# A change to a kernel

A Trainium2 kernel in Tile. Each change is traced through the code before it is run; then its result is given, and at the end why.

## The inputs

From the reference program:

~~~python
D_MODEL = 2048
BATCH = 1
SEQ = 256
DEPTH = 2
MEM_LEN = 256
RET_HEADS = 4
RET_WIDTH = D_MODEL // 4
RET_DV = RET_WIDTH // RET_HEADS
RET_DK = RET_DV
RET_CHUNK = 128
S5_WIDTH = D_MODEL // 4
S5_GROUP = 16
S5_GROUPS = S5_WIDTH // S5_GROUP
S5_STATE = 64
DIFF_WIDTH = D_MODEL // 2
DIFF_HEADS = 8
DIFF_DV = DIFF_WIDTH // DIFF_HEADS
DIFF_DQK = DIFF_DV // 2
Q_BLOCK = 128
REL_BUCKETS = 32
REL_MAX_DIST = 128
X_HEADS = 4
X_HEAD_DIM = 128
X_WIDTH = X_HEADS * X_HEAD_DIM
D_FF = 4 * D_MODEL
EPS = 1e-6
MIX_WIDTH = RET_WIDTH + S5_WIDTH + DIFF_WIDTH
RET_QK_W = RET_HEADS * RET_DK
DIFF_QK_W = DIFF_HEADS * 2 * DIFF_DQK
IN_SIZES = (RET_QK_W, RET_QK_W, RET_WIDTH, RET_WIDTH, S5_WIDTH, DIFF_QK_W, DIFF_QK_W, DIFF_WIDTH)
IN_WIDTH = int(sum(IN_SIZES))
IN_SPLITS = tuple(int(v) for v in np.cumsum(IN_SIZES)[:-1])
kernel_name = 'hybrid_ret_s5_diffattn_block'
~~~

The reference program's inputs, by name, type and shape:

~~~text
x: float32 [1, 256, 2048]
mem: float32 [1, 256, 2048]
positions: int32 [1, 256]
rel_bias: float32 [32, 8]
w_in: float32 [2, 2048, 5632]
w_out: float32 [2, 2048, 2048]
lam_re: float32 [2, 32, 64]
lam_im: float32 [2, 32, 64]
log_dt: float32 [2, 32]
b_re: float32 [2, 32, 64, 16]
b_im: float32 [2, 32, 64, 16]
c_re: float32 [2, 32, 16, 64]
c_im: float32 [2, 32, 16, 64]
d_skip: float32 [2, 512]
w_glu: float32 [2, 512, 512]
lam_q1: float32 [2, 64]
lam_k1: float32 [2, 64]
lam_q2: float32 [2, 64]
lam_k2: float32 [2, 64]
g_subln: float32 [2, 128]
w_xq: float32 [2, 2048, 512]
w_xkv: float32 [2, 2048, 1024]
w_xo: float32 [2, 512, 2048]
w_up: float32 [2, 2048, 8192]
w_down: float32 [2, 8192, 2048]
g_mix_pre: float32 [2, 2048]
g_mix_post: float32 [2, 2048]
g_mem: float32 [2, 2048]
g_x_pre: float32 [2, 2048]
g_x_post: float32 [2, 2048]
g_mlp_pre: float32 [2, 2048]
g_mlp_post: float32 [2, 2048]
~~~

## The kernel

This version passes the check below. Parts that the changes do not touch are left out, as marked.

~~~python
import math
from contextlib import ExitStack
import concourse.bass as bass
import concourse.tile as tile
from concourse import mybir
from concourse._compat import with_exitstack
F32 = mybir.dt.float32
F32R = mybir.dt.float32r
I32 = mybir.dt.int32
BF16 = mybir.dt.bfloat16
AF = mybir.ActivationFunctionType
ALU = mybir.AluOpType
# ... lines 13 to 15 left out
P = 128
D = 2048
S = 256
NK = D // P
L = 2
# ... lines 21 to 23 left out
DKW = 384
C_RQ, C_RK, C_RV, C_RG, C_DV = 0, 1, 2, 3, 4
G_SU, G_DQ, G_DK = 0, 2, 6
def inv_2pi_parts(n, bits=12):
    from fractions import Fraction
    pi = Fraction(31415926535897932384626433832795028841971693993751058209749445923, 10 ** 64)
    r = 1 / (2 * pi)
    out = []
    for _ in range(n):
        e = 0
        while r * Fraction(2) ** e < 2 ** (bits - 1):
# ... lines 35 to 37 left out
        out.append(float(part))
        r -= part
    return out
class Trunk:
    def __init__(self, ctx, tc, ins, out):
        self.ctx, self.tc, self.nc, self.i, self.out = ctx, tc, tc.nc, ins, out
        self.bg = []
# ... lines 45 to 50 stand in the diff
    def nm(self, s):
        self.uid += 1
        return f"{s}_{self.uid}"
    def pool(self, name, bufs=1, space=None, ctx=None, **kw):
        if space is not None:
            kw["space"] = space
        return (ctx or self.ctx).enter_context(self.tc.tile_pool(name=name, bufs=bufs, **kw))
    def sm(self, tag="sm"):
        return self.ps_sm.tile([P, 512], F32, tag="sm", name=self.nm("sm"))
    def tick(self, n=1):
        for _ in range(n):
            while self.bg:
                try:
                    next(self.bg[0])
                    break
                except StopIteration:
                    self.bg.pop(0)
            else:
                return
    def pause(self, n):
        for _ in range(n):
            yield
    def lanes(self, *gens):
        gens = list(gens)
        while gens:
            for g in list(gens):
                if next(g, 0) is not None:
                    gens.remove(g)
                else:
                    yield
    def drain(self, upto=None):
        while self.bg and (upto is None or upto in self.bg):
            self.tick()
    def consts(self):
# ... lines 85 to 95 stand in the diff
        nc.vector.tensor_scalar(m[:, 0:n], ss, scale, EPS, ALU.mult, ALU.add)
        nc.gpsimd.tensor_tensor(out=out, in0=m[:, 0:n], in1=self.mhalf[:, 0:n], op=ALU.pow)
    def square_sum(self, src, accum, n=512):
        j = self.tmp.tile([P, 512], BF16, tag="junk", name=self.nm("junk"), bufs=1)
        self.nc.scalar.activation(j[:, 0:n], src, AF.Square, accum_out=accum)
    def split_act(self, hi, lo, src):
        self.nc.scalar.copy(out=hi, in_=src)
        self.nc.vector.tensor_tensor(out=lo, in0=src, in1=hi.bitcast(F32), op=ALU.subtract)
    def plan(self):
# ... lines 105 to 111 stand in the diff
                for g in groups + [G_DQ + 2 * half, G_DQ + 2 * half + 1, G_DK + 2 * half, G_DK + 2 * half + 1]:
                    yield from chunk("w_inb", g, range(4))
                yield from chunk("w_ina", C_DV + half, range(8))
            for ks in (self.KO, self.KD):
                for c in range(2):
                    yield from chunk("w_out", c, ks)
# ... lines 118 to 130 left out
    def fetch(self):
        key = next(self.todo, None)
        if key is None:
            return
        src = self.i[key[0]]
        for k in key[1]:
# ... lines 137 to 148 stand in the diff
            n = len(self.have)
            self.fetch()
            if len(self.have) == n:
                break
        key, hi, lo = self.have.pop(0)
        assert key == (name, idx), (key, name, idx)
        return hi, lo
    def T8(self, slot, shape, dt=F32R, name="t"):
# ... lines 157 to 164 stand in the diff
            self.nc.vector.scalar_tensor_tensor(out=hT[j][:, q, 1, ts_], in0=src[:, q, :], scalar=g, in1=hi.bitcast(F32), op0=ALU.mult, op1=ALU.subtract)
# ... lines 166 to 174 stand in the diff
        ps = self.sm()
        for q in range(4):
            nc.tensor.transpose(ps[:, q * P:(q + 1) * P], src[:, q * P:(q + 1) * P], self.ident)
        ts_ = slice(t * P, (t + 1) * P)
        self.scale_split(hT, j, ts_, ps.rearrange("p (a b) -> p a b", a=4), gcol)
    def after(self, dst, src):
# ... lines 181 to 194 stand in the diff
        yield from par
    def x_stat(self, t):
        ss = self.tmp.tile([P, 4], F32, tag="tiny", name=self.nm("ss"), bufs=8)
        for j in range(4):
            self.square_sum(self.x[:, t, j * 512:(j + 1) * 512], ss[:, j:j + 1])
        return self.total_rstd(ss)
    def total_rstd(self, ss):
        tot = self.tmp.tile([P, 4], F32, tag="tiny", name=self.nm("tot"), bufs=8)
        self.nc.vector.tensor_reduce(out=tot[:, 0:1], in_=ss, axis=AX.X, op=ALU.add)
        r = self.tmp.tile([P, 1], F32, tag="rs", name=self.nm("rs"), bufs=8)
        self.rstd(r, tot[:, 0:1], 1.0 / D, 1)
        return r
    def mm_A(self, a, lhs, kp, w, t, first, last):
        hi, lo = w
        for kk in range(2):
            h = lhs(2 * kp + kk)
            xh, xl = h[:, 0, t * P:(t + 1) * P], h[:, 1, t * P:(t + 1) * P]
            self.nc.tensor.matmul(a, lhsT=xh, rhs=hi[:, kk, :], start=first and kk == 0, stop=False)
            self.nc.tensor.matmul(a, lhsT=xh, rhs=lo[:, kk, :], start=False, stop=False)
            self.nc.tensor.matmul(a, lhsT=xl, rhs=hi[:, kk, :], start=False, stop=last and kk == 1)
    def acc2(self):
        return self.ps_acc.tile([P, 2, 512], F32, tag="acc", name=self.nm("acc"))
    def proj_A(self, lhs, nk, wap, c, sink, arg=None, kps=None, lag=(0, 0)):
        acc = self.acc2()
        kps = kps or list(range(nk // 2))
        n = len(kps)
        ws = {}
        def do(t, p):
            if self.first is not None and p % 2 == 0 and next(self.first, 0) is not None:
                self.first = None
            if p not in ws:
                ws[p] = self.wpiece(*wap, c, kps[p])
            self.mm_A(acc[:, t, :], lhs, kps[p], ws[p], t, p == 0, p == n - 1)
        l0, l1 = lag
        order = []
        p1 = 0
        for p in range(n):
            order.append((0, p))
            behind = l0 if p < n // 2 else l1
            while p1 <= p - behind:
                order.append((1, p1))
                p1 += 1
        for t, p in order:
            do(t, p)
            if t == 0:
                self.tick(self.nt)
        if l1:
            sink(acc, arg, 0, 1)
        for p in range(p1, n):
            do(1, p)
        if l1:
# ... lines 246 to 251 stand in the diff
        ws = []
        for kp in range(nk // 4):
            w = self.wpiece(*wap, c, kp)
            if split:
                self.mm_Bt(acc, rhs, kp, w, 0, kp == 0, kp == nk // 4 - 1)
                ws.append(w)
            else:
                hi, lo = w
                if halves:
                    for t in range(2):
                        self.mm_Bh(acc[:, t, :], rhs, kp, hi, lo, slice(t * P, (t + 1) * P), kp == 0, kp == nk // 4 - 1)
                    self.tick(self.nt)
                    continue
                for kk in range(4):
                    k = 4 * kp + kk
                    h = rhs(k)
                    for t in range(2):
                        a, cs = acc[:, t, 0:S], slice(t * P, (t + 1) * P)
                        nc.tensor.matmul(a, lhsT=hi[:, kk, cs], rhs=h[:, 0, :], start=(k == 0), stop=False)
                        nc.tensor.matmul(a, lhsT=hi[:, kk, cs], rhs=h[:, 1, :], start=False, stop=False)
                        nc.tensor.matmul(a, lhsT=lo[:, kk, cs], rhs=h[:, 0, :], start=False, stop=(k == nk - 1))
            self.tick(self.nt)
        for kp, w in enumerate(ws):
            self.mm_Bt(acc, rhs, kp, w, 1, kp == 0, kp == nk // 4 - 1)
        if split or halves:
            lo = self.tmp.tile([P, 2, S], F32, tag="f512", name=self.nm("ul"), bufs=2)
            nc.scalar.copy(out=lo, in_=acc[:, :, S:2 * S])
            s = self.tmp.tile([P, 2, S], F32, tag="b512", name=self.nm("us"), bufs=2)
            nc.vector.tensor_tensor(out=s, in0=acc[:, :, 0:S], in1=lo, op=ALU.add)
# ... lines 281 to 283 left out
    def mm_Bh(self, a, rhs, kp, hi, lo, cs, first, last):
        nc = self.nc
        turned = cs.start > 0 and not first
        for wide in ((False, True) if turned else (True, False)):
            for kk in range(4):
                h = rhs(4 * kp + kk)
                if wide:
                    nc.tensor.matmul(a, lhsT=hi[:, kk, cs], rhs=h, start=first and kk == 0, stop=last and turned and kk == 3)
                else:
                    nc.tensor.matmul(a[:, 0:S], lhsT=lo[:, kk, cs], rhs=h[:, 0, :], start=False, stop=last and not turned and kk == 3)
    def mm_Bt(self, acc, rhs, kp, w, tt, first, last):
        nc = self.nc
        hi, lo = w
        for kk in range(4):
            h = rhs(4 * kp + kk)[:, :, tt * P:(tt + 1) * P]
            for t in range(2):
# ... lines 300 to 306 stand in the diff
        t, ah, al, acc, f = (wk(F32) for _ in range(5))
        ii = wk(I32)
        v.tensor_scalar(t, ang, 4097.0, None, ALU.mult)
        v.tensor_tensor(out=f, in0=t, in1=ang, op=ALU.subtract)
        v.tensor_tensor(out=ah, in0=t, in1=f, op=ALU.subtract)
        v.tensor_tensor(out=al, in0=ang, in1=ah, op=ALU.subtract)
        v.tensor_scalar(acc, al, c[3], None, ALU.mult)
        for a, cc in ((ah, c[4]), (al, c[2]), (ah, c[3])):
            v.scalar_tensor_tensor(out=acc, in0=a, scalar=cc, in1=acc, op0=ALU.mult, op1=ALU.add)
        for a, cc in ((al, c[1]), (ah, c[2]), (al, c[0]), (ah, c[1]), (ah, c[0])):
            v.tensor_scalar(ii, a, cc, None, ALU.mult)
            v.scalar_tensor_tensor(out=f, in0=a, scalar=cc, in1=ii, op0=ALU.mult, op1=ALU.subtract)
            v.tensor_tensor(out=acc, in0=acc, in1=f, op=ALU.add)
        v.tensor_copy(ii, acc)
        v.tensor_tensor(out=f, in0=acc, in1=ii, op=ALU.subtract)
        v.scalar_tensor_tensor(out=t, in0=f, scalar=0.5, in1=f, op0=ALU.is_gt, op1=ALU.subtract)
# ... lines 323 to 330 stand in the diff
        v.tensor_scalar(x, a, -87.0, 88.0, ALU.max, ALU.min)
        v.tensor_scalar(k, x, 1.4426950408889634, None, ALU.mult)
        v.scalar_tensor_tensor(out=r, in0=k, scalar=-0.693359375, in1=x, op0=ALU.mult, op1=ALU.add)
        v.scalar_tensor_tensor(out=r, in0=k, scalar=2.12194440e-4, in1=r, op0=ALU.mult, op1=ALU.add)
        cs = [1.0 / math.factorial(n) for n in range(10)]
        v.tensor_scalar(p, r, cs[9], None, ALU.mult)
        for n in range(8, 0, -1):
            v.scalar_tensor_tensor(out=p, in0=p, scalar=cs[n], in1=r, op0=ALU.add, op1=ALU.mult)
        v.tensor_scalar(k, k, 127.0, 8388608.0, ALU.add, ALU.mult)
        v.scalar_tensor_tensor(out=out, in0=p, scalar=1.0, in1=k.bitcast(F32), op0=ALU.add, op1=ALU.mult)
    def params(self):
        nc, i, cp = self.nc, self.i, self.cp
        v = nc.vector
        sc = self.T8(6, [P, 2048], F32, "par")
        used = [0]
        class Scratch:
            def tile(_, shape, dt, name=None):
                n = 1
                for s_ in shape[1:]:
                    n *= s_
                a = sc[:, used[0]:used[0] + n]
                used[0] += n
                if dt != F32:
                    a = a.bitcast(dt)
                if len(shape) > 2:
                    names = "abcd"[:len(shape) - 1]
                    a = a.rearrange(f"p ({' '.join(names)}) -> p {' '.join(names)}", **{names[k]: shape[k + 1] for k in range(len(names))})
                return a
        wp = Scratch()
        if True:
            pt = wp.tile([P, PT_N], F32)
# ... lines 362 to 367 stand in the diff
            dt_ = cp.tile([P, 2, 32], F32, name="tabd")
            self.tabd = dt_
            for r in range(2):
                v.tensor_tensor(out=dt_[:, r].rearrange("p (g h) -> p g h", g=4), in0=part("tab")[:, 8 * r:8 * r + 8].unsqueeze(1).to_broadcast([P, 4, 8]),
# ... lines 372 to 434 stand in the diff
            v.reciprocal(out=den, in_=den)
            v.tensor_scalar(nr, pr[:, 1, :], -1.0, None, ALU.add)
            ni = pi[:, 1, :]
            self.fz = cp.tile([P, 2, 32], F32, name="fz")
            v.tensor_tensor(out=t1, in0=nr, in1=lr, op=ALU.mult)
            v.tensor_tensor(out=t2, in0=ni, in1=li, op=ALU.mult)
            v.tensor_tensor(out=t1, in0=t1, in1=t2, op=ALU.add)
            v.tensor_tensor(out=self.fz[:, 0, :], in0=t1, in1=den, op=ALU.mult)
            v.tensor_tensor(out=t1, in0=ni, in1=lr, op=ALU.mult)
            v.tensor_tensor(out=t2, in0=nr, in1=li, op=ALU.mult)
            v.tensor_tensor(out=t1, in0=t1, in1=t2, op=ALU.subtract)
            v.tensor_tensor(out=self.fz[:, 1, :], in0=t1, in1=den, op=ALU.mult)
            self.lam = cp.tile([P, L], F32, name="lam")
            lv = part("lam").rearrange("p (a x) -> p a x", a=4)
            pr4 = self.tmp.tile([P, 2, L, 64], F32, tag="b512", name="lamp", bufs=2)
            for k in range(2):
                v.tensor_tensor(out=pr4[:, k].rearrange("p l d -> p (l d)"), in0=lv[:, 2 * k, :], in1=lv[:, 2 * k + 1, :], op=ALU.mult)
            sd = wp.tile([P, 2, L], F32, name="lams")
            v.tensor_reduce(out=sd, in_=pr4, axis=AX.X, op=ALU.add)
            ed = wp.tile([P, 2, L], F32, name="lame")
            nc.scalar.activation(ed, sd, AF.Exp)
            v.tensor_tensor(out=self.lam, in0=ed[:, 0, :], in1=ed[:, 1, :], op=ALU.subtract)
            for l in range(L):
                v.tensor_scalar(self.lam[:, l:l + 1], self.lam[:, l:l + 1], 0.8 - 0.6 * math.exp(-0.3 * l), -1.0, ALU.add, ALU.mult)
# ... lines 459 to 461 left out
    def s5_bufs(self, l):
        if l == 0:
            return [self.T8(4, [P, 2048], F32, "ws"), self.T8(5, [P, 2048], F32, "ws"), self.ws2]
        return [self.s5w.tile([P, 2048], F32, name=self.nm("ws")), self.s5w.tile([P, 2048], F32, name=self.nm("ws")), self.s5w.tile([P, 1664], F32, name=self.nm("ws"))]
    def s5_setup(self, l, gate=None):
        nc, i = self.nc, self.i
        v = nc.vector
        bufs = self.s5_bufs(l)
# ... lines 470 to 488 left out
        tb = take(0, 0, 2, 16, 64) if l else self.T8(6, [P, 2, 16, 64], F32, "rt")
# ... lines 490 to 604 left out
    def su_sink(self, acc, arg):
        dst, f = arg
# ... lines 607 to 618 left out
    def s5_main(self, l, st):
# ... lines 620 to 628 left out
        def parts(u):
# ... lines 630 to 667 left out
        def emit(u):
            _, _, toe, cou = parts(u)
# ... lines 670 to 677 left out
            t1 = p.tile([P, 128], F32, tag="gl", name=self.nm("gl"), bufs=2)
            nc.scalar.activation(t1, y, AF.Square)
            v.tensor_scalar(t1, t1, 0.044715, 1.0, ALU.mult, ALU.add)
            t2 = p.tile([P, 128], F32, tag="gl", name=self.nm("gl"), bufs=2)
# ... lines 682 to 695 left out
        wg = self.tp.tile([P, 2, 4, 256], F32, tag="KV", name=self.nm("wg"), bufs=1)
# ... lines 697 to 710 left out
        for c in range(2):
            raw = wg[:, c]
            hl = self.T8(4 + c, [P, 2, 4, 256], F32R, "gw")
            hi, lo = hl[:, 0], hl[:, 1]
# ... lines 715 to 731 left out
    def t5(self):
# ... lines 733 to 737 left out
        cp = self.cp
        th = self.misc[:, 1:2]
        posk, posq = self.ipk[:, 0:256], self.ipk[:, 320:322]
        tb = cp.tile([P, 3, 32], BF16, name="tabs")
# ... lines 742 to 747 left out
        kv = self.tp.tile([P, 2048], F32, tag="KV", name="t5b", bufs=1)
        d = kv[:, 0:DKW].bitcast(I32)
        blocks = ((0, 0, 128, 0), (1, 128, 256, 4096))
        for t, k0, w, _ in blocks:
            nc.gpsimd.tensor_tensor(out=d[:, k0:k0 + w], in0=posq[:, t:t + 1].to_broadcast([P, w]), in1=posk[:, 0:w], op=ALU.subtract)
        near = kv[:, 512:512 + DKW // 2].bitcast(BF16)
# ... lines 754 to 798 left out
        ps = self.sm()
        for q in range(4):
            nc.tensor.transpose(ps[:, q * P:(q + 1) * P], st[:, q * P:(q + 1) * P], self.ident)
        nc.scalar.copy(out=dst[:, :, t * P:(t + 1) * P], in_=ps.rearrange("p (a b) -> p a b", a=4))
    def diff_heads(self, l, srcs, yds):
# ... lines 804 to 808 left out
        def probs(hh):
            bias = p.tile([P, DKW], F32, tag="bias", name=self.nm("bias"), bufs=2)
            nc.gpsimd.dma_start(out=bias, in_=self.biasd[hh])
            e = es[hh] = p.tile([P, 2, DKW], F32, tag="e", name=self.nm("e"), bufs=2)
            nm = p.tile([P, 2, 2], F32, tag="nm", name=self.nm("nm"), bufs=3)
            sm = p.tile([P, 2, 2], F32, tag="smx", name=self.nm("smx"), bufs=3)
# ... lines 815 to 871 left out
    def rope(self, acc, dst, t0=0, t1=2):
        nc = self.nc
        outs = []
        v = nc.vector
        for t in range(2):
            a = self.tmp.tile([P, 8, 64], F32, tag="b512", name=self.nm("ra"), bufs=2)
            b = self.tmp.tile([P, 8, 64], F32, tag="b512", name=self.nm("rb"), bufs=2)
            src = acc[:, t, :].rearrange("p (a b) -> p a b", a=8)
# ... lines 880 to 892 left out
    def ret_heads(self, l, qT, kT, rv, rg, st):
# ... lines 894 to 906 left out
        def apply(h):
            pt = pts.pop(h)
            hs = slice(h * P, h * P + P)
# ... lines 910 to 919 left out
        for t in range(2):
# ... lines 921 to 926 left out
            for h in range(4):
                hs = slice(h * P, h * P + P)
                v.scalar_tensor_tensor(out=o[:, hs], in0=po[t][:, hs], scalar=r[:, h:h + 1], in1=rg[:, t, hs], op0=ALU.mult, op1=ALU.mult)
            yield
            ps = self.sm()
            for h in range(4):
                nc.tensor.transpose(ps[:, h * P:(h + 1) * P], o[:, h * P:(h + 1) * P], self.ident)
            ts_ = slice(t * P, (t + 1) * P)
            self.split_act(yr[:, :, 0, ts_], yr[:, :, 1, ts_], ps.rearrange("p (a b) -> p a b", a=4))
    def silu(self, acc, dst, t0=0, t1=2):
        nc = self.nc
# ... lines 938 to 944 stand in the diff
        c, = arg
        nc = self.nc
        for t in range(t0, t1):
            self.square_sum(acc[:, t, :], self.yss[:, t, c:c + 1])
        cs = slice(c * 512, (c + 1) * 512)
        nc.vector.tensor_tensor(out=self.y[:, t0:t1, cs], in0=acc[:, t0:t1, :], in1=self.gpost[:, cs].unsqueeze(1).to_broadcast([P, t1 - t0, 512]), op=ALU.mult)
    def begin_post(self, gname, l):
        self.y = self.yp.tile([P, 2, D], F32, tag="y", name=self.nm("y"))
        self.gpost = self.yp.tile([P, D], F32, tag="gp", name=self.nm("gp"))
        self.nc.sync.dma_start(out=self.gpost, in_=self.i[gname][l:l + 1, :].to_broadcast([P, D]))
        self.yss = self.tmp.tile([P, 2, 4], F32, tag="yss", name=self.nm("yss"), bufs=2)
    def residual(self, t, rfix=None):
        nc = self.nc
        v = nc.vector
        if rfix is None:
            r = self.total_rstd(self.yss[:, t, :])
        else:
            r2 = self.tmp.tile([P, 1], F32, tag="rs", name=self.nm("r2"), bufs=8)
            v.tensor_tensor(out=r2, in0=rfix, in1=rfix, op=ALU.mult)
            r4 = self.tmp.tile([P, 1], F32, tag="rs", name=self.nm("r4"), bufs=8)
            v.tensor_scalar(r4, r2, r2, 1.0 / D, ALU.mult, ALU.mult)
            tot = self.tmp.tile([P, 4], F32, tag="tiny", name=self.nm("tot"), bufs=8)
            v.tensor_reduce(out=tot[:, 0:1], in_=self.yss[:, t, :], axis=AX.X, op=ALU.add)
            r = self.tmp.tile([P, 1], F32, tag="rs", name=self.nm("rs"), bufs=8)
            self.rstd(r, tot[:, 0:1], r4, 1)
            v.tensor_tensor(out=r, in0=r, in1=r2, op=ALU.mult)
        for j in range(4):
            cs = slice(j * 512, (j + 1) * 512)
            v.scalar_tensor_tensor(out=self.x[:, t, cs], in0=self.y[:, t, cs], scalar=r, in1=self.x[:, t, cs], op0=ALU.mult, op1=ALU.add)
            yield j
    def residual_then_T(self, hT, gcol, rfix=None, late=False):
        rs = []
        for t in range(2):
            with self.tc.high_priority(offset=1000):
# ... lines 979 to 984 left out
        ss = self.tmp.tile([P, 4], F32, tag="tiny", name=self.nm("ss"), bufs=8)
# ... lines 986 to 992 left out
        ones = self.tmp.tile([P, 2, P], F32, tag="b512", name=self.nm("ones"), bufs=2)
        nc.vector.memset(ones[:, 0, :], 1.0)
        ps = self.sm()
# ... lines 996 to 998 left out
        nc.scalar.copy(out=dst, in_=ps[:, 0:S])
    def mem_stat(self):
        nc = self.nc
        self.rmem = self.cp.tile([P, 2], F32, name="rmem")
        for t in range(2):
            ss = self.tmp.tile([P, 4], F32, tag="tiny", name=self.nm("ss"), bufs=8)
            m = self.tp.tile([P, 2048], F32, tag="KV", name=self.nm("mem"), bufs=1)
            self.after(m[:, 0:1], self.rv0)
            nc.gpsimd.dma_start(out=m, in_=self.i["mem"][0, t * P:(t + 1) * P, :])
            yield
            for j in range(4):
                self.square_sum(m[:, j * 512:(j + 1) * 512], ss[:, j:j + 1])
            r = self.total_rstd(ss)
            nc.vector.tensor_copy(self.rmem[:, t:t + 1], r)
            yield
    def plain(self, acc, arg):
        dst, f = arg
        self.nc.scalar.copy(out=dst[:, f:f + 2, :], in_=acc)
    def scaled(self, acc, arg):
        dst, f, row = arg
# ... lines 1019 to 1062 left out
    def cross_out(self, soft, eTs, xyT):
# ... lines 1064 to 1066 left out
        for t in range(2):
# ... lines 1068 to 1077 left out
            ts_ = slice(t * P, (t + 1) * P)
            self.split_act(xyT[:, :, 0, ts_], xyT[:, :, 1, ts_], ps.rearrange("p (a b) -> p a b", a=4))
    def proj_xo(self, l, xyT):
        w = ("w_xo", l)
        lhs = lambda k: xyT[:, k]
        pair = {}
        cur = []
        for t, c in ((0, 0), (0, 1), (1, 0), (0, 2), (1, 1), (0, 3), (1, 2), (1, 3)):
# ... lines 1086 to 1097 left out
            cs = slice(c * 512, (c + 1) * 512)
# ... lines 1099 to 1106 left out
    def down_sink(self, acc, arg, t0, t1):
# ... lines 1108 to 1110 left out
        cs = slice(c * 512, (c + 1) * 512)
# ... lines 1112 to 1120 left out
    def mlp(self, l, hT, rm):
        i = self.i
        for sc in range(4):
            uts = []
            for g in range(8):
                if g % 2 == 0:
                    uts.append(self.T8(4 + g // 2, [P, 4, 2, S], F32R, "uT"))
                self.proj_B(lambda k: hT[k // 4][:, k % 4], NK, ("w_up", l), sc * 8 + g, self.up_sink, (uts[-1][:, 2 * (g % 2):2 * (g % 2) + 2],), split=(sc == 0 and g == 0), halves=True)
            if sc == 0 and not rm:
                for t in range(2):
                    r = self.cp.tile([P, 1], F32, tag="rm", name=self.nm("rm"), bufs=2)
                    self.nc.vector.tensor_copy(r, self.stat_of(t, uts[0]))
                    rm.append(r)
            if sc == 0 and l + 1 < L:
                self.bg.append(self.s5_setup(l + 1, uts[0]))
            for c in range(4):
                self.proj_A(lambda k: uts[k // 4][:, k % 4], 16, ("w_down", l, sc), c, self.down_sink, (sc, c),
                            lag=(0, self.LAG) if (sc, c) == (3, 3) else (0, 0))
    def layer(self, l, hT):
        nc, i = self.nc, self.i
        v = nc.vector
        hk = lambda k: hT[k // 4][:, k % 4]
        w, wb = ("w_ina", l), ("w_inb", l)
        tk = self.TICKS[l]
        self.ahead = self.AHEAD[0 if l == 0 else 1]
        self.rush = l == 0
        self.nt = tk[0]
        with ExitStack() as mx:
            self.mixp = self.pool("mix", ctx=mx, reuse_waits="tile")
            def new(tag):
                return self.mixp.tile([P, 4, S], F32, tag=tag, name=self.nm(tag), bufs=2)
            def vsink(acc, dst, t0, t1):
                for t in range(t0, t1):
                    nc.scalar.activation(dst[:, t, :], acc[:, t, :], AF.Copy, scale=self.r_x[t])
# ... lines 1155 to 1173 stand in the diff
                if self.par is not None:
# ... lines 1175 to 1183 stand in the diff
                self.bg.append(self.ret_heads(l, rq, rk, rvv, rg, st))
                self.nt = tk[2]
                suP = new("dv").rearrange("p f (j c) -> p f j c", j=4)
                for f in range(0, 4, 2):
                    self.proj_B(hk, NK, wb, G_SU + f // 2, self.su_sink, (suP, f))
                self.drain()
            self.nt = tk[3]
            self.rush = False
            self.ahead = self.AHEAD[2]
            with ExitStack() as s5:
# ... lines 1194 to 1196 left out
                self.bg.append(gen)
                if l == 0:
                    gen = self.bg[-1] = self.lanes(gen, self.t5())
                dq, dk, dv = new("dq"), new("dk"), new("dv")
                dvv = dv.rearrange("p (t x) c -> p t (x c)", t=2)
                self.proj_2B(hk, wb, G_DQ, dq)
                self.proj_2B(hk, wb, G_DK, dk)
                self.proj_A(hk, NK, w, C_DV, vsink, dvv)
                self.drain(gen)
            self.nt = tk[4]
            self.ahead = self.AHEAD[3]
            yd = [self.T8(4, [P, 4, 2, S], F32R, "yd"), self.T8(5, [P, 4, 2, S], F32R, "yd")]
            with ExitStack() as df:
                self.dfp = self.pool("df", ctx=df, reuse_waits="tile")
                srcs = [(dq, dk, dvv)]
                self.bg.append(self.diff_heads(l, srcs, yd))
                dq, dk, dv = new("dq"), new("dk"), new("dv")
                srcs.append((dq, dk, dv.rearrange("p (t x) c -> p t (x c)", t=2)))
                self.proj_2B(hk, wb, G_DQ + 2, dq)
                self.proj_2B(hk, wb, G_DK + 2, dk)
                self.proj_A(hk, NK, w, C_DV + 1, vsink, srcs[1][2])
# ... lines 1218 to 1228 left out
        with ExitStack() as cx:
# ... lines 1230 to 1242 left out
            kv = self.tp.tile([P, 2, 1024], F32, tag="KV", name=self.nm("kv"), bufs=1)
# ... lines 1244 to 1249 left out
            for f in range(0, 4, 2):
                self.proj_B(mk, NK, ("w_xk", l), f // 2, self.scaled, (self.kv, f, self.row))
            qT = self.xp.tile([P, 4, S], F32, name=self.nm("xq"))
            xk = lambda k: hx[k // 4][:, k % 4]
            for f in range(0, 4, 2):
                self.proj_B(xk, NK, ("w_xq", l), f // 2, self.plain, (qT, f))
            soft = self.cross_scores(l, qT, rx)
            self.begin_post("g_x_post", l)
            def xvsink(acc, *_):
                for t in range(2):
                    nc.scalar.activation(self.vx[:, t, :], acc[:, t, :], AF.Copy, scale=self.rmem[:, t:t + 1])
            self.proj_A(mk, NK, ("w_xv", l), 0, xvsink)
# ... lines 1262 to 1267 left out
        with ExitStack() as cx:
# ... lines 1269 to 1274 left out
            if l + 1 < L:
                hT = self.newT("hT", 0)
                self.r_x = self.residual_then_T(hT, (l + 1) * 16, rm)
                return hT
            for t in range(2):
                for j in self.residual(t, rm[t]):
# ... lines 1281 to 1291 stand in the diff
        self.cp = self.pool("cp")
        self.tp = self.pool("tp")
        self.wp = self.pool("wp")
        self.tmp = self.pool("tmp")
        self.dp = self.pool("dp", space=DRAM)
        self.ps_acc = self.pool("psacc", bufs=2, space=PSUM)
        self.ps_sm = self.pool("pssm", bufs=4, space=PSUM)
        self.x = self.cp.tile([P, 2, D], F32, name="x")
        self.row = self.cp.tile([P, S], F32, name="row")
# ... lines 1301 to 1312 stand in the diff
def kernel_body(ctx: ExitStack, tc: tile.TileContext, ins: dict, out: bass.AP):
    Trunk(ctx, tc, ins, out).run()
_INS = ['x', 'mem', 'positions', 'rel_bias', 'w_in', 'w_out', 'lam_re', 'lam_im', 'log_dt', 'b_re', 'b_im',
        'c_re', 'c_im', 'd_skip', 'w_glu', 'lam_q1', 'lam_k1', 'lam_q2', 'lam_k2', 'g_subln',
        'w_xq', 'w_xkv', 'w_xo', 'w_up', 'w_down', 'g_mix_pre', 'g_mix_post', 'g_mem',
# ... lines 1318 to 1325 left out
PK, PK_N = spans([("ident", 128), ("gT", 128), ("dsk", 32), ("misc", 8), ("gs", 256)])
PT, PT_N = spans([("inv", 64), ("lre", 32), ("lim", 32), ("ldt", 32), ("lam", 512), ("bdm", 32), ("tab", 16)])
IP_N = 322
def layouts(x):
# ... lines 1330 to 1343 left out
    out["w_ina"] = tile_a(np.concatenate([x["w_in"][:, :, 0:2048], x["w_in"][:, :, 4608:5632]], axis=2))
# ... lines 1345 to 1359 left out
    gT = np.concatenate([x[n].reshape(L * NK, P) for n in ("g_mix_pre", "g_x_pre", "g_mlp_pre", "g_mem")]).T
    dsk = np.tile(x["d_skip"].reshape(L * 16, 32).T, (4, 1))
    lo = [float(b) if b < 16 else float(math.ceil(16 * 8 ** ((b - 16) / 16) - 1e-9)) for b in range(32)]
    lo[0] = -3.0e38
    misc = np.zeros((P, 8), f)
    misc[:, 0] = math.pi / 2
    misc[:, 1] = np.tile(np.array(lo, f), 4)
# ... lines 1367 to 1391 left out
def kernel(**inputs):
# ... lines 1393 to 1398 left out
    arrays, args = {}, {}
    host = layouts({n: _np.asarray(inputs[n]) for n in _INS})
    for name, a in host.items():
        arrays[f"in_{name}_dram"] = a
        args[name] = nc.dram_tensor(f"in_{name}_dram", a.shape, _mybir.dt.from_np(a.dtype), kind="ExternalInput").ap()
# ... lines 1404 to 1409 left out
~~~

## The check

Each version is built for the chip and then run in the instruction-level simulator with its race detector on. The run must end, and the outputs must be finite and agree with the reference within bounds. A version can fail by a data race, a semaphore race, a deadlock, NaN or inf, wrong values, a read of memory that it has not written, or a refusal by the build. The simulator fills memory that was never written with NaN and refuses most reads of bytes that still belong to an earlier tile. Tile gives a tile its slot at its first write; tiles of one tag take their slots in the order in which the code first writes them, while other ready work may be reordered; a deadlock over slots is found when the kernel is built.

## Change 1, to the kernel above

~~~diff
--- before.py
+++ after.py
@@ -45,6 +45,7 @@
         self.first = None
         self.have = []
         self.rush = False
+        self.fresh = True
         self.todo = self.plan()
         self.uid = 0
         self.queue = 0
@@ -85,11 +86,21 @@
         nc, i = self.nc, self.i
         cp = self.cp
         pk = cp.tile([P, PK_N], F32, name="pk")
-        nc.sync.dma_start(out=pk, in_=i["pk"])
+        nc.sync.dma_start(out=pk[:, 0:PK["gT"][1]], in_=i["pk"][:, 0:PK["gT"][1]])
         self.ident, self.gT, self.dsk = (pk[:, PK[n][0]:PK[n][1]] for n in ("ident", "gT", "dsk"))
         self.misc, self.gs = pk[:, PK["misc"][0]:PK["misc"][1]], pk[:, PK["gs"][0]:PK["gs"][1]].rearrange("p (l e) -> p l e", l=L)
         self.mhalf = cp.tile([P, 4], F32, name="mhalf")
         nc.gpsimd.memset(self.mhalf, -0.5)
+        self.rest = (pk[:, PK["gT"][1]:PK_N], i["pk"][:, PK["gT"][1]:PK_N])
+    def warm_up(self):
+        nc = self.nc
+        z = self.tmp.tile([P, 512], BF16, tag="junk", name="warm", bufs=1)
+        nc.vector.memset(z, 0.0)
+        ps = self.sm()
+        for _ in range(self.WARM):
+            nc.tensor.matmul(ps, lhsT=z[:, 0:P], rhs=z, start=True, stop=True)
+        t = self.tmp.tile([P, 4], F32, tag="tiny", name=self.nm("warm"), bufs=8)
+        nc.scalar.copy(out=t, in_=self.mhalf)
     def rstd(self, out, ss, scale, n):
         nc = self.nc
         m = self.tmp.tile([P, 4], F32, tag="tiny", name=self.nm("ms"), bufs=8)
@@ -105,7 +116,9 @@
         for l in range(L):
             def chunk(n, c, kps, *pre):
                 return [(n, (l, *pre, c, k)) for k in kps]
-            for c in (C_RV, C_RG, C_RQ, C_RK):
+            for c, k in self.PAIR:
+                yield "w_ina", (l, (C_RV, C_RG)[c], k)
+            for c in (C_RQ, C_RK):
                 yield from chunk("w_ina", c, range(8))
             for half in range(2):
                 groups = [] if half else [G_SU, G_SU + 1]
@@ -137,12 +150,21 @@
             src = src[k]
         a, b = src.shape[1:]
         raw = self.wp.tile([P, a, b], F32, tag="raw", name=self.nm("raw"), bufs=self.NRAW)
-        self.nc.sync.dma_start(out=raw, in_=src)
+        parts = [raw]
+        if self.fresh:
+            self.fresh = False
+            parts = [raw[:, n:n + 1] for n in range(a)]
+            for n in range(a):
+                self.nc.scalar.dma_start(out=parts[n], in_=src[:, n:n + 1])
+        else:
+            self.nc.sync.dma_start(out=raw, in_=src)
         hi = self.wp.tile([P, a, b], F32R, tag="hi", name=self.nm("hi"), bufs=self.NHL)
         lo = self.wp.tile([P, a, b], F32R, tag="lo", name=self.nm("lo"), bufs=self.NHL)
         with self.tc.high_priority(offset=50 if self.rush else 0):
-            self.nc.scalar.copy(out=hi, in_=raw)
-            self.nc.vector.tensor_tensor(out=lo, in0=raw, in1=hi.bitcast(F32), op=ALU.subtract)
+            for n, r in enumerate(parts):
+                h, w = (hi, lo) if len(parts) == 1 else (hi[:, n:n + 1], lo[:, n:n + 1])
+                self.nc.scalar.copy(out=h, in_=r)
+                self.nc.vector.tensor_tensor(out=w, in0=r, in1=h.bitcast(F32), op=ALU.subtract)
         self.have.append((key, hi, lo))
     def wpiece(self, name, *idx):
         while len(self.have) <= self.ahead:
@@ -157,8 +179,8 @@
         return self.tp.tile(shape, dt, tag=f"T{slot}", name=self.nm(name), bufs=1)
     def newT(self, name, first):
         return [self.T8(first + q, [P, 4, 2, S], F32R, name) for q in range(4)]
-    def scale_split(self, hT, j, ts_, src, gcol):
-        for q in range(4):
+    def scale_split(self, hT, j, ts_, src, gcol, qs=range(4)):
+        for q in qs:
             g = self.gT[:, gcol + 4 * j + q:gcol + 4 * j + q + 1]
             hi = hT[j][:, q, 0, ts_]
             self.nc.scalar.activation(hi, src[:, q, :], AF.Copy, scale=g)
@@ -166,9 +188,13 @@
     def from_T(self, hT, srcT, gcol, room=None):
         for j in range(4):
             raw = room[j // 2][:, j % 2] if room else self.wp.tile([P, 4, S], F32, tag="raw", name=self.nm("rawT"), bufs=self.NRAW)
-            self.nc.sync.dma_start(out=raw, in_=srcT[:, 4 * j:4 * j + 4, :])
-            with self.tc.high_priority(offset=1000 if room else 0):
-                self.scale_split(hT, j, slice(0, S), raw, gcol)
+            cuts = ((0, 1), (1, 2), (2, 4)) if room and j == 0 else ((0, 4),)
+            for c0, c1 in cuts:
+                self.nc.sync.dma_start(out=raw[:, c0:c1], in_=srcT[:, 4 * j + c0:4 * j + c1, :])
+                with self.tc.high_priority(offset=1000 if room else 0):
+                    self.scale_split(hT, j, slice(0, S), raw, gcol, range(c0, c1))
+                if j == 0 and c1 < 4 and room:
+                    yield
             yield
     def build_T(self, hT, src, t, j, gcol):
         nc = self.nc
@@ -181,14 +207,16 @@
         self.nc.gpsimd.tensor_copy(dst, (src[:, 0, 0, 0:1] if len(src.shape) == 4 else src[:, 0, 0:1]).bitcast(F32))
     def load_x(self, t):
         self.after(self.x[:, t, 0:1], self.hT0[2 + t])
-        self.nc.sync.dma_start(out=self.x[:, t, :], in_=self.i["x"][0, t * P:(t + 1) * P, :])
+        for c in range(2):
+            cs = slice(c * D // 2, (c + 1) * D // 2)
+            self.nc.gpsimd.dma_start(out=self.x[:, t, cs], in_=self.i["x"][0, t * P:(t + 1) * P, cs])
     def begin(self):
         par = self.params()
         self.r_x = []
         for n in range(15):
             next(par, None)
-            if n in (8, 12):
-                self.load_x((n - 8) // 4)
+            if n in (9, 12):
+                self.load_x((n - 9) // 3)
             if n > 12:
                 self.r_x.append(self.x_stat(n - 13))
             yield
@@ -246,6 +274,29 @@
             sink(acc, arg, 1, 2)
         else:
             sink(acc, arg, 0, 2)
+    def proj_pair(self, lhs, wap, cs, sinks, args, lag):
+        accs = [self.acc2(), self.acc2()]
+        ws = {}
+        def do(t, n):
+            c, k = self.PAIR[n]
+            if t == 0:
+                if self.first is not None and c == 0 and k % 2 == 0:
+                    for _ in range(1 if k else 3):
+                        if self.first is not None and next(self.first, 0) is not None:
+                            self.first = None
+                ws[n] = self.wpiece(*wap, cs[c], k)
+            self.mm_A(accs[c][:, t, :], lhs, k, ws[n], t, k == 0, k == 7)
+            if t == 1:
+                del ws[n]
+                if k == 7:
+                    sinks[c](accs[c], args[c], 0, 2)
+        done = 0
+        for n in range(len(self.PAIR)):
+            do(0, n)
+            while done <= n - (lag if n < len(self.PAIR) // 2 else 0):
+                do(1, done)
+                done += 1
+            self.tick(self.nt)
     def proj_B(self, rhs, nk, wap, c, sink, arg=None, split=False, halves=False):
         nc = self.nc
         acc = self.acc2()
@@ -300,7 +351,7 @@
                 a = acc[:, t, 0:512].rearrange("p (u x) -> p u x", u=2)[:, :, tt * P:(tt + 1) * P]
                 nc.tensor.matmul(a, lhsT=hi[:, kk, t * P:(t + 1) * P], rhs=h, start=first and kk == 0, stop=False)
                 nc.tensor.matmul(a, lhsT=lo[:, kk, t * P:(t + 1) * P], rhs=h, start=False, stop=last and kk == 3)
-    def sincos(self, ang, n, sn, cs, wk):
+    def sincos(self, ang, outs, wk):
         nc = self.nc
         v = nc.vector
         c = inv_2pi_parts(5)
@@ -323,8 +374,9 @@
         v.scalar_tensor_tensor(out=f, in0=t, scalar=0.5, in1=t, op0=ALU.is_gt, op1=ALU.subtract)
         v.scalar_tensor_tensor(out=t, in0=f, scalar=-1.0, in1=f, op0=ALU.mult, op1=ALU.max)
         tp = 6.283185
-        nc.scalar.activation(sn, f, AF.Sin, scale=tp)
-        nc.scalar.activation(cs, t, AF.Sin, scale=-tp, bias=self.misc[:, 0:1])
+        for c, sn, cs in outs:
+            nc.scalar.activation(sn, f[:, c], AF.Sin, scale=tp)
+            nc.scalar.activation(cs, t[:, c], AF.Sin, scale=-tp, bias=self.misc[:, 0:1])
     def exp_small(self, out, a, wk):
         v = self.nc.vector
         x, k, r, p = wk
@@ -362,6 +414,7 @@
             part = lambda n: pt[:, PT[n][0]:PT[n][1]]
             inv, lre, li, ldt = part("inv"), part("lre"), part("lim"), part("ldt")
             self.ipk = self.ws2[:, 1664:1664 + IP_N].bitcast(I32)
+            nc.sync.dma_start(out=self.rest[0], in_=self.rest[1])
             nc.sync.dma_start(out=pt, in_=i["pt"])
             nc.gpsimd.dma_start(out=self.ipk, in_=i["ip"])
             pos = self.ipk[:, 320:322]
@@ -372,63 +425,54 @@
                                 in1=part("bdm").rearrange("p (g h) -> p g h", g=4), op=ALU.mult)
             v.tensor_tensor(out=dt_[:, 0], in0=dt_[:, 0], in1=dt_[:, 1], op=ALU.subtract)
             yield
-            N = 32
-            def wk(shape_n, tag):
-                def f(dt):
-                    return wp.tile([P, shape_n], dt, name=self.nm(tag))
-                return f
-            w32, wa = wk(32, "w"), wk(160, "wa")
-            dt, lr, mag = w32(F32), w32(F32), w32(F32)
-            ex = [w32(F32), w32(I32), w32(F32), w32(F32)]
+            w32 = lambda dt=F32, n=32: wp.tile([P, n], dt, name=self.nm("w"))
+            kv = self.tp.tile([P, 2048], F32, tag="KV", name="trigw", bufs=1)
+            NA = 416
+            dt, lr = w32(), w32()
+            magp = w32(n=96)
+            mag = magp[:, 0:32]
+            ex = [w32(), w32(I32), w32(), w32()]
             self.exp_small(dt, ldt, ex)
             yield
             v.tensor_scalar(lr, lre, -1e-4, None, ALU.min)
-            t = w32(F32)
+            t = w32()
             v.tensor_tensor(out=t, in0=lr, in1=dt, op=ALU.mult)
             self.exp_small(mag, t, ex)
             yield
-            tb = self.tmp.tile([P, 512], F32, tag="b512", name="angb", bufs=2)
-            ang, spare = tb[:, 0:160], [tb[:, 160:320], tb[:, 320:480]]
+            tb, tc2 = (self.tmp.tile([P, 512], F32, tag="b512", name=n, bufs=2) for n in ("angb", "angc"))
+            ang = tb[:, 0:NA]
             posf = wp.tile([P, 2], F32, name="posf")
             v.tensor_copy(posf, pos)
             for k in range(2):
                 v.tensor_scalar(ang[:, k * 64:(k + 1) * 64], inv, posf[:, k:k + 1], None, ALU.mult)
-            v.tensor_tensor(out=ang[:, 128:160], in0=li, in1=dt, op=ALU.mult)
-            self.sn = cp.tile([P, 160], F32, name="sn")
-            self.cs = cp.tile([P, 160], F32, name="cs")
-            self.sincos(ang, 160, self.sn, self.cs, lambda dt: wa(dt) if not spare else (spare.pop() if dt == F32 else spare.pop().bitcast(dt)))
-            yield
-            ui, ur = self.sn[:, 128:160], self.cs[:, 128:160]
+            th = ang[:, 320:352]
+            v.tensor_tensor(out=th, in0=li, in1=dt, op=ALU.mult)
+            for k, m in enumerate((4.0, 8.0, 16.0, 32.0, 64.0, 128.0)):
+                v.tensor_scalar(ang[:, 128 + 32 * k:160 + 32 * k], th, m, None, ALU.mult)
+            for k, m in enumerate((2.0, 3.0)):
+                v.tensor_scalar(ang[:, 352 + 32 * k:384 + 32 * k], th, m, None, ALU.mult)
+            self.trig = cp.tile([P, 2, 320], F32, name="trig")
+            self.rot = self.trig[:, :, 128:320].rearrange("p r (n q) -> p r n q", n=6)
+            near = [w32(n=96), w32(n=96)]
+            room = [kv[:, NA * k:NA * k + NA] for k in range(4)] + [tc2[:, 0:NA], w32(n=NA)]
+            self.sincos(ang, ((slice(0, 320), self.trig[:, 1], self.trig[:, 0]), (slice(320, NA), near[1], near[0])),
+                        lambda dt: room.pop() if dt == F32 else room.pop().bitcast(dt))
+            yield
             self.pw = cp.tile([P, 3, 5, 32], F32, name="pw")
             pr, pi = self.pw[:, 1], self.pw[:, 2]
             v.memset(pr[:, 0, :], 1.0)
             v.memset(pi[:, 0, :], 0.0)
-            v.tensor_tensor(out=pr[:, 1, :], in0=mag, in1=ur, op=ALU.mult)
-            v.tensor_tensor(out=pi[:, 1, :], in0=mag, in1=ui, op=ALU.mult)
-            t1, t2 = w32(F32), w32(F32)
-            def cmul(or_, oi, ar, ai, br, bi):
-                v.tensor_tensor(out=t1, in0=ar, in1=br, op=ALU.mult)
-                v.tensor_tensor(out=t2, in0=ai, in1=bi, op=ALU.mult)
-                v.tensor_tensor(out=or_, in0=t1, in1=t2, op=ALU.subtract)
-                v.tensor_tensor(out=t1, in0=ar, in1=bi, op=ALU.mult)
-                v.tensor_tensor(out=t2, in0=ai, in1=br, op=ALU.mult)
-                v.tensor_tensor(out=oi, in0=t1, in1=t2, op=ALU.add)
-            for m in range(2, 5):
-                cmul(pr[:, m, :], pi[:, m, :], pr[:, m // 2, :], pi[:, m // 2, :], pr[:, m - m // 2, :], pi[:, m - m // 2, :])
+            self.m4 = cp.tile([P, 32], F32, name="m4")
+            v.tensor_tensor(out=magp[:, 32:64], in0=mag, in1=mag, op=ALU.mult)
+            v.tensor_tensor(out=magp[:, 64:96], in0=magp[:, 32:64], in1=mag, op=ALU.mult)
+            v.tensor_tensor(out=self.m4, in0=magp[:, 32:64], in1=magp[:, 32:64], op=ALU.mult)
+            for r in range(2):
+                v.tensor_tensor(out=self.pw[:, 1 + r, 1:4, :].rearrange("p m q -> p (m q)"), in0=magp, in1=near[r], op=ALU.mult)
+                v.tensor_tensor(out=self.pw[:, 1 + r, 4, :], in0=self.m4, in1=self.rot[:, r, 0, :], op=ALU.mult)
             nc.scalar.mul(self.pw[:, 0], pi, -1.0)
-            yield
-            self.rot = cp.tile([P, 2, 6, 32], F32, name="rot")
-            a2 = [w32(F32), w32(F32)]
-            cmul(a2[0], a2[1], ur, ui, ur, ui)
-            cmul(self.rot[:, 0, 0, :], self.rot[:, 1, 0, :], a2[0], a2[1], a2[0], a2[1])
-            for n in range(1, 6):
-                b = self.rot[:, :, n - 1, :]
-                cmul(self.rot[:, 0, n, :], self.rot[:, 1, n, :], b[:, 0, :], b[:, 1, :], b[:, 0, :], b[:, 1, :])
-            self.m4 = cp.tile([P, 32], F32, name="m4")
-            v.tensor_tensor(out=t, in0=mag, in1=mag, op=ALU.mult)
-            v.tensor_tensor(out=self.m4, in0=t, in1=t, op=ALU.mult)
-            yield
-            den, nr, t3 = w32(F32), w32(F32), w32(F32)
+            t1, t2 = w32(), w32()
+            yield
+            den, nr, t3 = w32(), w32(), w32()
             v.tensor_tensor(out=den, in0=lr, in1=lr, op=ALU.mult)
             v.tensor_tensor(out=t3, in0=li, in1=li, op=ALU.mult)
             v.tensor_tensor(out=den, in0=den, in1=t3, op=ALU.add)
@@ -938,7 +982,9 @@
         v = nc.vector
         for t in range(2):
             e = self.tmp.tile([P, 512], F32, tag="b512", name=self.nm("se"), bufs=2)
-            nc.scalar.activation(e, acc[:, t, :], AF.Tanh, scale=self.hr_x[t])
+            h = self.dfp.tile([P, 1], F32, name=self.nm("hrx"))
+            v.tensor_scalar(h, self.r_x[t], 0.5, None, ALU.mult)
+            nc.scalar.activation(e, acc[:, t, :], AF.Tanh, scale=h)
             v.tensor_scalar(e, e, 0.5, 0.5, ALU.mult, ALU.add)
             v.scalar_tensor_tensor(out=dst[:, t, :], in0=acc[:, t, :], scalar=self.r_x[t], in1=e, op0=ALU.mult, op1=ALU.mult)
     def post_sink(self, acc, arg, t0, t1):
@@ -1155,19 +1201,15 @@
             with ExitStack() as rp:
                 self.dfp = self.pool("rp", ctx=rp, reuse_waits="tile")
                 self.dec = self.dfp.tile([P, 4, S], F32, name=self.nm("dec"))
-                self.hr_x = []
                 self.csr = self.dfp.tile([P, 2, 2, 64], F32, name=self.nm("csr"))
                 rq, rk, rv = new("dq"), new("dk"), new("dv")
                 rvv = rv.rearrange("p (t x) c -> p t (x c)", t=2)
                 rg = self.dfp.tile([P, 2, 512], F32, tag="rg", name=self.nm("rg"))
-                self.proj_A(hk, NK, w, C_RV, vsink, rvv, lag=(self.LAG, 0))
-                for t in range(2):
-                    n = self.dfp.tile([P, 1], F32, name=self.nm("hrx"))
-                    v.tensor_scalar(n, self.r_x[t], 0.5, None, ALU.mult)
-                    self.hr_x.append(n)
                 self.rv0 = rvv
-                self.nt = tk[5]
-                self.proj_A(hk, NK, w, C_RG, self.silu, rg)
+                def rvsink(acc, dst, t0, t1):
+                    for t in range(t0, t1):
+                        nc.scalar.copy(out=dst[:, t, :], in_=acc[:, t, :])
+                self.proj_pair(hk, w, (C_RV, C_RG), (rvsink, self.silu), (rvv, rg), 0 if l == 0 else self.LAG)
                 self.after(self.dec[:, 0, 0:1], rvv)
                 nc.gpsimd.dma_start(out=self.dec, in_=i["c_dec"])
                 self.nt = tk[1]
@@ -1175,9 +1217,11 @@
                     self.drain(self.par)
                     self.par = None
                 for t in range(2):
-                    v.tensor_scalar(self.csr[:, 0, t], self.cs[:, t * 64:(t + 1) * 64], self.r_x[t], None, ALU.mult)
-                    v.tensor_scalar(self.csr[:, 1, t], self.sn[:, t * 64:(t + 1) * 64], self.r_x[t], None, ALU.mult)
+                    v.tensor_scalar(self.csr[:, :, t], self.trig[:, :, t * 64:(t + 1) * 64], self.r_x[t], None, ALU.mult)
                 self.proj_A(hk, NK, w, C_RQ, self.rope, rq)
+                for t in range(2):
+                    v.tensor_scalar(self.csr[:, :, t], self.csr[:, :, t], self.r_x[t], None, ALU.mult)
+                self.nt = tk[5]
                 self.proj_A(hk, NK, w, C_RK, self.rope, rk)
                 self.row_of(self.row, self.r_x)
                 st = {}
@@ -1281,11 +1325,12 @@
                     cs = slice(j * 512, (j + 1) * 512)
                     nc.sync.dma_start(out=self.out[0, t * P:(t + 1) * P, cs], in_=self.x[:, t, cs])
     LAG = 4
-    PAUSE = 8
+    WARM = 9
+    PAIR = [(c, k) for k in range(5) for c in range(2)] + [(0, 5), (0, 6), (1, 5), (0, 7), (1, 6), (1, 7)]
     DIFF = [(4 * h, 4 * h + 2, 4 * h + 3, 4 * h + 6) for h in range(4)] + [(16, 19, 25, 27), (18, 21, 27, 29), (25, 27, 29, 31), (27, 29, 31, 33)]
     KO, KD = [2, 3, 0, 1, 4, 5], [6, 7]
     AHEAD = (2, 2, 2, 2, 2, 2, 2)
-    TICKS = ((2, 1, 2, 2, 1, 2), (1, 1, 1, 1, 1, 1))
+    TICKS = ((1, 1, 2, 2, 1, 2), (1, 1, 1, 1, 1, 1))
     NRAW, NHL = 3, 5
     def run(self):
         nc = self.nc
@@ -1301,12 +1346,13 @@
         self.s5d = [[self.dp.tile([P, 1280], F32, name=f"s5d_{l}_{u}") for u in range(8)] for l in range(L)]
         self.rotd = [self.dp.tile([P, 8, 2, 128], F32, name=f"rotd_{l}") for l in range(L)]
         self.consts()
+        self.warm_up()
         hT = self.newT("hT", 0)
         self.hT0 = hT
         self.first = self.from_T(hT, self.i["xT"], 0, [self.T8(4 + c, [P, 2, 4, S], F32, "xr") for c in range(2)])
         self.ws2 = self.T8(7, [P, 2048], F32, "ws2")
         self.par = self.begin()
-        self.bg += [self.par, self.pause(self.PAUSE), self.s5_setup(0), self.mem_stat()]
+        self.bg += [self.par, self.s5_setup(0), self.mem_stat()]
         for l in range(L):
             hT = self.layer(l, hT)
 @with_exitstack
~~~

### Trace

1. Hunks in order.
 - `__init__`: flag `fresh`.
 - `consts`: `pk` is loaded only to column `PK["gT"][1]` = 256, and `self.rest` keeps the other half. `warm_up` touches tags `junk`, `sm` and `tiny`.
 - `plan`: RV/RG pieces follow `PAIR`.
 - `fetch`: the first piece is split per row group on the scalar queue.
 - `scale_split`, `from_T`: `qs`, and three cuts of block 0.
 - `load_x`: two gpsimd DMAs. `begin`: loads at 9 and 12.
 - `proj_pair`: two `acc` tiles open together.
 - `sincos`, `params`: 416 angles at once, scratch in KV and `b512`; `trig` replaces `sn`, `cs` and `rot`.
 - `silu`: makes its own half scale.
 - `layer`: RV is left unscaled and K takes the scale twice.
 - Constants and `run`: `WARM`, `PAIR`, `TICKS`; the pause is gone.

2. `pk` halves. Who writes `misc`, `dsk` and `gs` before they are read? `nc.sync.dma_start(out=self.rest[0], in_=self.rest[1])` runs in the first step of `params`. The first printed read is the `misc[:, 0:1]` bias in `sincos`, in the fourth step. `from_T` needs only `gT`, columns 128:256, which is in the first half. Closed by that DMA line.

3. `warm_up`. `memset(z, 0.0)` fills all 512 bf16 columns before nine matmuls use them. The output is 512 fp32, one bank, which is the per-matmul limit in the Trainium skill's PSUM page. Each matmul has `start=True`, so no old sum enters. The final copy reads `mhalf` columns 0:4, set by the gpsimd memset in `consts`. The result is never read, so later users of `junk` and `sm` wait only on these instructions.

4. Piece order. `PAIR` has 10 + 6 = 16 entries: (0,0),(1,0),…,(0,4),(1,4),(0,5),(0,6),(1,5),(0,7),(1,6),(1,7). `plan` yields `(l, (C_RV, C_RG)[c], k)`; `wpiece(*wap, cs[c], k)` asks for the same key in the same order, so the assert holds. Each c sees k from 0 to 7 in order. C_RQ and C_RK follow, eight pieces each, as `proj_A` asks.

5. First piece. `parts` holds `raw[:, 0:1]` and `raw[:, 1:2]`; each DMA fills the part that its copy and subtract read. The `hi` and `lo` slices match in shape. The two parts cover the whole tile.

6. Is hT written before the matmuls read it? `from_T` in block 0 has cuts (0,1), (1,2) and (2,4); it yields after the first two and then at the outer `yield`, three steps in all. At (0,0) the loop makes three `next` calls, so all of block 0 is emitted before `mm_A` reads h = 0, 1. (0,1) reads h = 2, 3, still block 0. (0,2) runs block 1 for h = 4, 5; (0,4), index 8, runs block 2; (0,6), index 11, runs block 3 for h = 12. Every c = 1 entry comes after c = 0 with the same k. Each `scale_split` reads only `q` inside the cut just loaded.

7. Background timing in layer 0. `self.nt` is 1 and iteration n ends in one tick, so tick n runs step n of `begin`. `load_x(0)` runs at 9 and reads `hT0[2]`, emitted at iteration 8. `load_x(1)` runs at 12 and reads `hT0[3]`, emitted at 11. `x_stat` runs at 13 and 14. `silu` needs both entries of `self.r_x`: it is called from `do(1, 15)` in iteration 15, before tick 15 but after tick 14. Both exist, with no slack. `rvsink`, at iteration 13, uses no `r_x`.

8. PSUM and weight slots. Each `acc` is [P, 2, 512] fp32, two banks; two of them fill `psacc` with bufs=2, and `sm` has the other four. Accumulation groups for (c, t) sit in four separate banks, so no `start` clears another group's bits. In layer 0 each piece is consumed at once. In layer 1 with lag 4, iteration n holds pieces n-4 to n and prefetch reaches n+2. With `NHL` = 5, piece n+1 needs the slot of n-4, whose last read, `do(1, n-4)`, is in iteration n ahead of `do(0, n+1)`. Piece n+2 needs n-3, freed in iteration n+1 ahead of `do(0, n+2)`. From n = 8 the lag is zero and held pieces drain. No cycle.

9. Scratch space. `sc` has 2048 columns. `pt` is 720; `dt` and `lr` 64; `magp` 96; `ex` 128; `t` 32; `posf` 2; `near` 192; the 416-wide tile; `t1` and `t2` 64; `den`, `nr` and `t3` 96; `sd` and `ed` 8. Sum 1818, leaving 230 for the few lines left out. KV takes 4 × 416 = 1664 of 2048; `tc2` and `tb` use 416 of 512. `sincos` asks for five fp32 tiles and one int, six in all, and `room` has six.

10. Trig layout. `ang` columns: 0:128 positions, 128:320 theta times 4 to 128, 320:416 theta times 1, 2, 3. All 416 are written before `sincos`. `trig[:, 1]` gets sine and `trig[:, 0]` cosine. `rot` is [P, 2, 6, 32] with entry 0 = u^4, as the removed squarings gave. `magp` holds mag, mag², mag³ and pairs with `near`; power 4 is `m4` times `rot[..., 0]`. These equal the removed `cmul` results. Users of `rot` are in left-out lines; shape and meaning are kept.

11. Tag order. KV: `trigw` is first written in step 3 of `begin`; `mem_stat` comes later in `bg`. `b512`: `angb`, `angc`, then `lamp`, which waits for `angb`, last read inside `sincos`. T4 and T5: with the pause gone, may `ws` overtake `xr`? `begin` occupies ticks 0 to 14, so `s5_setup(0)` starts at tick 15 at the earliest, while the last `xr` write and read were emitted at iteration 11. Ordered.

12. Scaling. Q is rotated with `csr` = trig·r; after the RQ sink, `csr` is multiplied by r again and K gets r². The term was (q r)(k r)(v r) and is now (q r)(k r²)v, with r per key row. The products agree if the core is linear in k and v jointly; the tail printed (`po` times `r` times `rg`) fits that, and the middle of `ret_heads` is left out. `csr[:, :, t]` and `trig[:, :, t*64:…]` are both [P, 2, 64].

13. `silu` allocates `h` in `dfp`, set to the `rp` pool before `proj_pair`, and writes it before the Tanh reads it. `load_x` writes both halves of `x`, covering the placeholder from `after`; Tile orders the overlap.

14. Weighing. No fault follows from the printed lines. The riskiest new access is `self.r_x[1]` in `silu`, closed by tick 14 running `self.r_x.append(self.x_stat(n - 13))` before iteration 15. What remains is the unseen users of `rot` and of K and V. The forecast is that the build succeeds and the values agree.

Verdict before the run: it passes the check (chance of passing: 83 in 100).

### Result

The version passed the check. It also gave the right result on a Trainium2 chip.

## Why change 1 passed

A near version read memory that it had not written, or went out of bounds:

~~~text
RuntimeError: Attempt to read data for sbuf tensor hT_6_116 (id: 15) accessed memory that's uninitialized
~~~

From that version to this one:

~~~diff
--- before.py
+++ after.py
@@ -207,5 +207,5 @@
         self.nc.gpsimd.tensor_copy(dst, (src[:, 0, 0, 0:1] if len(src.shape) == 4 else src[:, 0, 0:1]).bitcast(F32))
     def load_x(self, t):
-        self.after(self.x[:, t, 0:1], self.hT0[3])
+        self.after(self.x[:, t, 0:1], self.hT0[2 + t])
         for c in range(2):
             cs = slice(c * D // 2, (c + 1) * D // 2)
@@ -214,10 +214,10 @@
         par = self.params()
         self.r_x = []
-        for n in range(12):
+        for n in range(15):
             next(par, None)
-            if n in (6, 8):
-                self.load_x((n - 6) // 2)
-            if n > 9:
-                self.r_x.append(self.x_stat(n - 10))
+            if n in (9, 12):
+                self.load_x((n - 9) // 3)
+            if n > 12:
+                self.r_x.append(self.x_stat(n - 13))
             yield
         yield from par
~~~

The easiest place to break is the one-column copy that `load_x` makes through `self.after`: it reads a column of an `hT0` block, so that block's write must come earlier in the code.

Three `next` calls at (0,0) emit block 0. Blocks 1, 2 and 3 are emitted at entries 4, 8 and 11 of `PAIR`. With `self.nt` at 1, step n of `begin` runs in the tick that ends iteration n. `if n in (9, 12):` with `self.hT0[2 + t]` therefore reads block 2 one iteration after entry 8, and block 3 one after entry 11. `if n > 12` then gives both statistics at 13 and 14, before `silu` at 15.

The near version called `load_x(0)` at step 6 and `load_x(1)` at step 8, both on `self.hT0[3]`, which is not written until iteration 11. The message names `hT_6_116`. Counting `nm` calls from `self.uid = 0`, `sm` and `warm` take 1 and 2 and the four `hT` tiles 3 to 6, so `hT_6` is `hT0[3]`.

The deciding rule comes from the message and the code order: a read placed before the write has no earlier write to wait for.

The trace in hindsight. The forecast was right. Steps 6 and 7 decided it: block 2 at index 8, block 3 at 11, loads at 9 and 12, statistics at 13 and 14, `silu` at 15; all recount. The scratch sum of 1818, the six tiles in `room` and the five held pieces at lag 4 also recount. The final step named `self.r_x[1]` as the riskiest access; the near version broke at the neighbouring one, the read of `hT0` in `load_x`, which step 7 had closed. Step 12 rested on the left-out middle of `ret_heads`, and step 10 on unseen users of `rot`. The passing check and the chip result settle both doubts for the values tested.

To carry over. When a change reorders generators that emit work by ticks, tabulate the iteration at which each block is written and at which each marker copy or load reads it. Every read must be emitted after its block's write, including a read that serves only for ordering.
